# A change to a kernel

A Trainium2 kernel in raw Bass. Each change is traced through the code before it is run; then its result is given, and at the end why.

## The inputs

From the reference program:

~~~python
D_MODEL = 1024
BATCH = 1
SEQ = 256
DEPTH = 2
A_HEADS = 4
A_DK = 64
A_DV = 64
B_HEADS = 8
B_GROUPS = 2
B_HPG = B_HEADS // B_GROUPS
B_DH = 64
C_HEADS = 4
C_DH = 64
MIX_WIDTH = A_HEADS * A_DV + B_HEADS * B_DH + C_HEADS * C_DH
D_FF = 4 * D_MODEL
ROPE_THETA = 500000.0
ROT_DIM = B_DH // 4
EPS = 1e-6
NEG_BIG = -1e30
POS_BIG = 1e30
TINY = 1e-30
HGRN_CHUNK = 64
CMP_BLOCK = 32
CMP_STRIDE = 16
CMP_HIDDEN = 128
SEL_BLOCK = 64
SEL_TOPK = 16
WINDOW = 512
NSA_QBLOCK = 64
FOX_QBLOCK = 128
IN_SPLIT = (
    A_HEADS * A_DK, A_HEADS * A_DK, A_HEADS * A_DV, A_HEADS * A_DV,
    B_HEADS * B_DH,
    B_GROUPS * B_DH, B_GROUPS * B_DH,
    B_GROUPS * B_DH, B_GROUPS * B_DH,
    B_GROUPS * B_DH, B_GROUPS * B_DH,
    3 * B_HEADS,
    C_HEADS * C_DH, C_HEADS * C_DH, C_HEADS * C_DH, C_HEADS,
)
IN_WIDTH = sum(IN_SPLIT)
CTX_LEN = 256
GRID_W = 64
HALF = 0.5
D_FF_2 = 2816
N_ADA = 9
CONV_CH = 384
CONV_K = 31
N_HEADS = 8
Q_LORA = 384
KV_LORA = 256
QK_NOPE = 64
def setup_inputs(seed=0):
    out = dict(first_inputs(seed))
    for name, value in second_inputs(seed + 1).items():
        if name != "x":
            out[name + "_2"] = value
    return out
def setup_inputs(seed=0):
    import zlib
    import numpy as np
    out = dict(_drawn_inputs(seed))
    spreads = {}
    factors = {'norm1_g': 2.701,
     'hgrn_lb_logits': 4.128,
     'hgrn_onorm_g': 7.458,
     'nsa_qn_g': 8.0,
     'nsa_kn_g': 8.0,
     'nsa_cmp_pos': 8.0,
     'fox_qn_g': 8.0,
     'fox_kn_g': 8.0,
     'fox_fb': 54.104,
     'ctx_2': 8.0,
     'c_ctx_2': 3.484,
     'b_ada_2': 5.036,
     'g_ffn1_2': 8.0,
     'g_mix_2': 8.0,
     'b_dw_2': 63.257,
     'ln_g_conv_2': 64.0,
     'ln_b_conv_2': 64.0,
     'b_pw_conv_2': 50.68,
     'g_qnorm_2': 8.0,
     'w_uq_2': 4.855,
     'g_kvnorm_2': 8.0,
     'b_fourier_2': 57.067,
     'b_bgate_2': 41.358,
     'g_ffn2_2': 8.0,
     'g_final_2': 7.745}
    for name, (base, spread) in spreads.items():
        noise = np.random.default_rng([zlib.crc32(name.encode()), seed]).standard_normal(out[name].shape)
        drawn = base * np.exp(spread * noise) if base else spread * noise
        out[name] = jnp.asarray(drawn.astype(out[name].dtype))
    for name, factor in factors.items():
        out[name] = (out[name] * factor).astype(out[name].dtype)
    return out
~~~

## The kernel

This version passes the check below. Parts that the changes do not touch are left out, as marked.

~~~python
from contextlib import ExitStack
import itertools
import numpy as np
import concourse.bass as bass
from concourse import mybir
F32 = mybir.dt.float32
U32 = mybir.dt.uint32
F32R = mybir.dt.float32r
BF16 = mybir.dt.bfloat16
ALU = mybir.AluOpType
ACT = mybir.ActivationFunctionType
AX_X = mybir.AxisListType.X
P = 128
D = 1024
KT = D // P
T = 256
TT = T // P
DEPTH = 2
# ... lines 19 to 21 left out
DH = 64
# ... lines 23 to 25 left out
N_CMP = 15
# ... lines 27 to 29 left out
FF1 = 4 * D // P
FF2 = 22
# ... lines 32 to 37 left out
ROPE = 32
# ... lines 39 to 41 left out
COL_GROUP = 32
COL_GROUPS = 4
class Product:
    def __init__(self, chunk, group, n, tiles, split, split0, own, early, shift):
        self.early, self.shift = early, shift
        self.chunk, self.group, self.n, self.tiles, self.cpg = chunk, group, n, tiles, len(tiles)
        self.split, self.split0, self.own = split, split0, own
        self.both_early = (tiles[:2] == (8, 8) and split == (0, 1)) or (tiles == (8,) and split == (0,) and n > 10)
class Segment:
    def __init__(self, pattern, chunk, times, at):
        self.pattern, self.chunk, self.times, self.at = pattern, chunk, times, at
class Group:
    def __init__(self, m, at, i, per):
        self.m, self.at, self.i, self.per = m, at, i, per
# ... lines 56 to 58 left out
        self.first, self.last = first, last
SLOTS = 4
SLOT_TILES = 8
# ... lines 62 to 73 left out
ADA_FROM = [0] + list(itertools.accumulate(ADA_QUADS))
# ... lines 75 to 78 left out
ALL_ROWS = 72 * DEPTH
ROWS_AT, ROW_STAGES = {}, (("ffn1", 0, FF2), ("ffn1_out", 0, KT), ("mrg_conv", 0, KT), ("mrg_four", 0, KT),
                           ("ffn2", 0, FF2), ("ffn2_out", 0, KT), ("ffn1", 1, FF2),
                           ("ffn1_out", 1, KT))
for name, l, n in ROW_STAGES:
    ROWS_AT[name, l] = sum(ADA_CHUNKS) + sum(x[2] for x in ROW_STAGES[:len(ROWS_AT)])
# ... lines 85 to 90 stand in the diff
def stream_plan():
    plan, chunk, group, split0 = {}, 0, 0, 0
    order = []
    for l in range(DEPTH):
        order += [("in_t", l, 18, (8,), (0,)), ("in_a", l, 7, (8, 8), ()), ("cmp", l, 1, (8,), ()),
                  ("ada", l, ADA_CHUNKS[l], (8,), ()), ("wo", l, 8, (8,), (0,)),
                  ("up", l, FF1, (8,), (0,)), ("down", l, 8, (8,) * 4, (0, 1, 2, 3))]
    for l in range(DEPTH):
        rows = (8,) if l == 0 else ()
        order += [("ffn1", l, FF2, (8, 8, 8), (0, 1)), ("ffn1_out", l, 8, (8, 8, 6, 8), (0, 1, 2)),
                  ("conv_in", l, CT, (8, 8), (0, 1)), ("lat_in", l, 10, (8,), (0,)),
                  ("uq", l, Q_TILES, (3,), ()), ("uk", l, QH // 2, (2,), ()), ("uv", l, 1, (8,), ()),
                  ("mrg_conv", l, 8, (8, 3) + rows, (0,)), ("mrg_four", l, 8, (8, 4) + rows, (0,)),
                  ("mrg_mla", l, 8, (8, 4), (0,)),
                  ("mix_out", l, 8, (8,), (0,)), ("ffn2", l, FF2, (8, 8) + rows, (0, 1)),
                  ("ffn2_out", l, 8, (8, 8, 6) + rows, (0, 1, 2))]
    for name, l, n, tiles, split in order:
        own = {"in_a": 1, "ffn1": 2, "ffn1_out": 3, "ffn2": 2, "ffn2_out": 3, "mrg_conv": 2,
               "mrg_four": 2}.get(name, len(tiles))
        early, shift = AHEAD.get((name, l), AHEAD.get(name, (1, 0)))
        plan[name, l] = Product(chunk, group, n, tiles, split, split0, own, early, shift)
        chunk += n * len(tiles)
# ... lines 113 to 119 left out
def segments():
    out, seen, pos = [], {}, 0
    for lin in PLAN.values():
        pattern = lin.tiles if len(set(lin.tiles)) > 1 else lin.tiles[:1]
        times = lin.n * lin.cpg // len(pattern)
# ... lines 125 to 140 left out
    at, out = 0, {}
# ... lines 142 to 223 left out
        for name, (at, n) in at_of.items():
# ... lines 225 to 229 left out
def pack_params(a):
    rows = {}
# ... lines 232 to 258 left out
        for name, (at, n) in at_of.items():
# ... lines 260 to 263 left out
def tiles(w):
# ... lines 265 to 273 left out
def pack_stream(a):
# ... lines 275 to 298 left out
    rows = np.concatenate([a["w_ada_2"][l].T.reshape(72, P, 8, P) for l in range(DEPTH)], 0)
# ... lines 300 to 356 left out
class Semaphores:
    def __init__(self, sem):
# ... lines 359 to 452 left out
        self.w_hi = sem("w_hi")
        self.w_lo = sem("w_lo")
        self.norm_value = sem("norm_value")
        self.norm_hi = sem("norm_hi")
        self.hid_lo = sem("hid_lo")
        self.split_normed = sem("split_normed")
        self.consts1 = sem("consts1")
        self.mix_hi = sem("mix_hi")
        self.mix_lo = sem("mix_lo")
        self.mrg_lo = sem("mrg_lo")
        self.branch_w = sem("branch_w")
        self.source_hi = sem("source_hi")
# ... lines 465 to 470 stand in the diff
        def sb(name, shape, dt=F32):
            at = free[0]
            free[0] += -(-4 * int(np.prod(shape[1:])) // 32) * 32
            assert free[0] <= nc.sbuf_usable_end, name
            return nc.alloc_sbuf_tensor_at(name, shape, dt, offset=at)
        def sem(name):
            return stack.enter_context(nc.semaphore(name))
        ring_at = free[0]
        ring = [sb(f"ring{n}", [P, SLOT_TILES * P]) for n in range(SLOTS)]
        w_lo = [nc.alloc_sbuf_tensor_at(f"w_lo{n}", [P, SLOT_TILES * P], F32R, offset=ring_at + 4 * SLOT_TILES * P * n)
                for n in range(SLOTS)]
        w_hi = sb("w_hi", [P, SLOTS, SLOT_TILES * P], F32R)
# ... lines 483 to 493 stand in the diff
        hid_lo_b = nc.alloc_sbuf_tensor_at("hid_lo_b", [P, 2, 2 * T], F32R, offset=work_at + 4 * 2048)
        mrg_hi = nc.alloc_sbuf_tensor_at("mrg_hi", [P, KT, 2 * T], F32R, offset=hid_at + 4 * 10 * 2 * T)
        mrg_lo = nc.alloc_sbuf_tensor_at("mrg_lo", [P, KT, 2 * T], F32R, offset=work_at + 4 * 4096)
        means_r = nc.alloc_sbuf_tensor_at("means_r", [P, 2, 2 * T], F32R, offset=work_at + 4 * 3072)
        con0 = sb("con0", [P, CONST_SETS[0][1]])
        con12 = sb("con12", [P, max(CONST_SETS[1][1], CONST_SETS[2][1] + 2 * D)])
        crow = con12[:, CONST_SETS[2][1]:CONST_SETS[2][1] + 2 * D]
        par0 = sb("par0", [P, PARAM_SETS[0][1]])
        par12 = sb("par12", [P, max(PARAM_SETS[1][1], PARAM_SETS[2][1])])
        mods = sb("mods", [P, DEPTH, 2 * 72])
        conds = sb("conds", [P, D])
        small = sb("small", [P, 405])
        sb("masks", [P, P])
        masks_at = free[0] - 4 * P
        mask_parts = nc.alloc_sbuf_tensor_at("mask_parts", [P, 2, P], BF16, offset=masks_at)
        ident_b, causal_b = mask_parts[:, 0, :], mask_parts[:, 1, :]
        sq = work[:, 4096:8192].rearrange("p (m t) -> p m t", t=2 * T)
        bank = [stack.enter_context(nc.psum_tensor(f"bank{b}", [P, 512], F32)) for b in range(8)]
# ... lines 512 to 525 left out
        limit = sum(x.n * x.cpg for x in PLAN.values()) if 2 in blocks else PLAN["ffn1", 0].chunk
# ... lines 527 to 548 left out
        (sm_b, pr_b, pt_b, rstd, lnb, fa_b, _, vtok_b, sg, kc, sga, mix_b, ada_row) = carve(
# ... lines 550 to 572 left out
        tmp2 = sm_b.rearrange("p (u t) -> p u t", u=2)
        tmp3 = pr_b.rearrange("p (u t) -> p u t", u=2)
# ... lines 575 to 591 left out
        used = [sem(f"used{s}") for s in range(SLOTS)]
        drained = [sem(f"drained{p}") for p in range(2)]
        s = Semaphores(sem)
        def turns(eng, lin, tail=0):
# ... lines 596 to 623 left out
        def slot_of(lin, g, c):
            return (lin.chunk + g.at * lin.cpg + c) % SLOTS
        def turn_of(lin, g, c):
            return (lin.chunk + g.at * lin.cpg + c) // SLOTS + g.i * (g.per * lin.cpg // SLOTS)
        def wait_weights(pe, lin, g, c):
            pe.wait_ge(landed[slot_of(lin, g, c)], (turn_of(lin, g, c) + 1) * 16)
        def split_number(lin, g, j):
            return lin.split0 + g.at * len(lin.split) + j + g.i * (g.per * len(lin.split))
        def split_high(act, lin, g, j):
# ... lines 633 to 635 left out
            slot = slot_of(lin, at, c)
            wait_weights(act, lin, at, c)
            w = lin.tiles[c] * P
            act.activation(w_hi[:, slot, 0:w], ring[slot][:, 0:w], ACT.Copy).then_inc(s.w_hi, 1)
        def wait_last(eng, lin):
            chunk = lin.chunk + (lin.n - 1) * lin.cpg + lin.own - 1
            eng.wait_ge(used[chunk % SLOTS], chunk // SLOTS + 1)
        def second_of(lin):
            if len(lin.split) > 1:
                return Group(0, 0, 0, period(lin.cpg)), lin.split[1]
            return Group(1, 1, 0, period(lin.cpg)), lin.split[0]
        def early_splits(split, eng, lin):
            for j in range(1, lin.early):
                split(eng, lin, Group(0, 0, 0, period(lin.cpg)), j)
        def split_low(eng, lin, g, j):
# ... lines 651 to 653 left out
            slot = slot_of(lin, at, c)
            number = split_number(lin, g, j)
            eng.wait_ge(s.w_hi, number + 1)
            w = lin.tiles[c] * P
            eng.tensor_tensor(w_lo[slot][:, 0:w], ring[slot][:, 0:w], w_hi[:, slot, 0:w].bitcast(F32),
                              ALU.subtract).then_inc(s.w_lo, 1)
        def first_split(split, eng, lin):
            split(eng, lin, Group(0, 0, 0, period(lin.cpg)), 0)
        def splits_ahead(split, eng, lin, g, following=None):
            for j in range(1, len(lin.split) + 1):
                split_ahead(split, eng, lin, g, j, following)
        def split_ahead(split, eng, lin, g, j, following=None):
# ... lines 666 to 674 left out
            elif following is not None and (at == 0 or at == 1 and not following.both_early and following.shift):
                split(eng, following, Group(0, 0, 0, period(following.cpg)), at)
        def wait_split(pe, lin, g, c):
            pe.wait_ge(s.w_lo, split_number(lin, g, lin.split.index(c)) + 1)
        def split_product(pe, lin, g, c, dst, wait_part, x_hi, x_lo, start=True, stop=True, order=None, by_row=False):
            wait_split(pe, lin, g, c)
            slot = slot_of(lin, g, c)
            order = order or range(lin.tiles[c])
            def low_pass(k):
                if g.at == 0:
                    wait_part(0, k)
                pe.matmul(dst, w_lo[slot][:, k * P:(k + 1) * P], x_hi(k), start=(start and k == order[0]), stop=False)
            def high_passes(k):
                high = w_hi[:, slot, k * P:(k + 1) * P]
                pe.matmul(dst, high, x_hi(k), start=False, stop=False)
                if g.at == 0:
                    wait_part(1, k)
                return pe.matmul(dst, high, x_lo(k), start=False, stop=(stop and k == order[-1]))
            if by_row and g.at == 0:
                for k in order:
                    low_pass(k)
                    mm = high_passes(k)
            else:
                for k in order:
                    low_pass(k)
# ... lines 700 to 705 stand in the diff
            return lambda k: hn_lo[:, k, 0:w]
        def parity(lin, g):
            return (lin.group + g.at) % 2
        def wait_banks(pe, lin, g):
            before = (lin.group + g.at) // 2 + g.i * (g.per // 2)
            if not (isinstance(before, int) and before == 0):
                pe.wait_ge(drained[parity(lin, g)], before)
        def wait_products(eng, lin, g):
            c = lin.own - 1
            eng.wait_ge(used[slot_of(lin, g, c)], turn_of(lin, g, c) + 1)
        def wait_drained(eng, lin, m):
            n = lin.group + m
            eng.wait_ge(drained[n % 2], n // 2 + 1)
# ... lines 719 to 745 left out
        def ada_pe(pe, l, t):
            for m in ada_started(l, t):
                h = [m < 4 * n for n in ADA_FROM[1:]].index(True)
                q, c = m // 4 - ADA_FROM[h], m % 4
                slot, turn = ada_chunk(m)
# ... lines 751 to 754 left out
                pe.wait_ge(landed[slot], (turn + 1) * 16)
                if m == 0:
                    pe.wait_ge(s.csilu, 1)
                for i in range(2):
                    k = 2 * c + i
                    rows = slice(k % COL_GROUPS * COL_GROUP, (k % COL_GROUPS + 1) * COL_GROUP)
# ... lines 761 to 763 left out
                mm.then_inc(used[slot], 1)
        def ada_act(act, l, t):
            for h in ada_done(l, t - 1):
                slot, turn = ada_chunk(4 * ADA_FROM[h + 1] - 1)
                act.wait_ge(used[slot], turn + 1)
# ... lines 769 to 771 left out
        def ada_dve(dve, l, t):
            for h in ada_done(l, t - 3):
                dve.wait_ge(s.ada_t, h + 1)
                quads, n = slice(ADA_FROM[h], ADA_FROM[h + 1]), 2 * ADA_QUADS[h]
                to = flat_mods.rearrange("p (q j c) -> p j q c", j=4, c=2)[:, :, quads, :]
# ... lines 777 to 782 left out
        def row_dot(dve, lin, g, c, to):
            slot = slot_of(lin, g, c)
# ... lines 785 to 788 left out
            dve.scalar_tensor_tensor(out=ring[slot][:, :], in0=ring[slot][:, :], scalar=1.0, in1=crow[:, D:2 * D],
                                     op0=ALU.mult, op1=ALU.mult, accum_out=to[:, 1:2]).then_inc(used[slot], 1)
# ... lines 791 to 797 left out
        def row_bias(dve, first, last):
            dve.drain()
            to = flat_mods[:, 2 * first:2 * last].rearrange("p (m c) -> p m c", c=2)
# ... lines 801 to 821 left out
        def norm_act(act, n, lin=None, before=None):
# ... lines 823 to 829 left out
            for c in range(w // T):
# ... lines 831 to 834 left out
                act.activation(rstd[:, t], lnb[:, t], ACT.Exp, scale=-0.5).then_inc(s.rstd, 1)
            if n < 2 * DEPTH:
                for k in range(KT):
                    act.wait_ge(s.norm_value, values_before(n) + k + 1)
                    act.activation(hn_hi[:, k, 0:w], sq[:, k, 0:w], ACT.Copy).then_inc(s.norm_hi, 1)
            elif is_split(n):
                l, which = divmod(n - 2 * DEPTH, 3)
                for k in range(KT):
# ... lines 843 to 847 left out
                    last.then_inc(s.norm_hi, 1)
# ... lines 849 to 866 left out
        def norm_low(dve, n, k):
            w = norm_width(n)
            dve.wait_ge(s.norm_hi, KT * n + k + 1)
# ... lines 870 to 875 left out
            last.then_inc(s.split_normed, 1)
# ... lines 877 to 904 left out
        def unit_scores(pe, x):
# ... lines 906 to 908 left out
            if x.kind == "cmp":
                for h in range(QH):
                    rows = slice(h % 2 * DH, h % 2 * DH + DH)
# ... lines 912 to 915 left out
            for hh in range(2):
                rows = slice(hh * DH, hh * DH + DH)
# ... lines 918 to 1083 left out
        def hg_pe(pe, l, k):
            for n in ([0] if k == SLOT_DIAG else []) + hg_step_at(k, 2):
# ... lines 1086 to 1093 left out
                for kt in range(2):
                    for tt in range(1 if far else TT):
                        for hh in range(2):
                            rows = slice(hh * DH, hh * DH + DH)
# ... lines 1098 to 1104 left out
        def hg_out_pe(pe, l):
            pe.wait_ge(s.hg_sc, (l + 1) * HG_STEPS)
            for kt in range(2):
                for hh in range(2):
                    rows, c0 = slice(hh * DH, hh * DH + DH), 128 + (2 * kt + hh) * DH
# ... lines 1110 to 1144 left out
        def hg_grow_dve(dve, l, n):
            dve.drain()
            if n == FAR:
# ... lines 1148 to 1155 left out
                dve.tensor_tensor(e[:, :, 0, :], e[:, :, 0, :], end(1), ALU.add).then_inc(s.hg_g, 1)
# ... lines 1157 to 1230 left out
        MIX_PARTS = (slice(0, 2), slice(2, 6), slice(6, 8))
        def mix_part(k):
            return 1 if k < 2 else 2 if k < 6 else 3
        def mix_high(act, l, part):
            rows = MIX_PARTS[part]
            act.activation(hn_hi[:, rows, 0:T], mixt[:, rows, :], ACT.Copy).then_inc(s.mix_hi, 1)
        def mix_low(dve, l, part):
            rows = MIX_PARTS[part]
            dve.wait_ge(s.mix_hi, 3 * l + part + 1)
            dve.tensor_tensor(hn_lo[:, rows, 0:T], mixt[:, rows, :], hn_hi[:, rows, 0:T].bitcast(F32),
                              ALU.subtract).then_inc(s.mix_lo, 1)
        def input_product(pe, lin, g, c, dst, norm, w):
            def wait_part(part, k):
                if c == 0:
                    pe.wait_ge((s.norm_hi, s.split_normed)[part], KT * norm + k + 1)
            split_product(pe, lin, g, c, dst, wait_part, normed_hi(w), normed_lo(w))
        def first_pair(pe, lin, n, w):
            at = [(Group(0, 0, 0, period(lin.cpg)), 0), second_of(lin)]
# ... lines 1249 to 1255 left out
            slot = [slot_of(lin, *at[c]) for c in range(2)]
            for c in range(2):
                pe.wait_ge(s.w_lo, lin.split0 + c + 1)
            for k in range(KT):
                pe.wait_ge(s.norm_hi, KT * n + k + 1)
                for c in range(2):
                    pe.matmul(dst[c], w_lo[slot[c]][:, k * P:(k + 1) * P], hn_hi[:, k, 0:w],
                              start=(k == 0), stop=False)
                    pe.matmul(dst[c], w_hi[:, slot[c], k * P:(k + 1) * P], hn_hi[:, k, 0:w], start=False, stop=False)
            for c in range(2):
                for k in range(KT):
                    if c == 0:
                        pe.wait_ge(s.split_normed, KT * n + k + 1)
                    mm = pe.matmul(dst[c], w_hi[:, slot[c], k * P:(k + 1) * P], hn_lo[:, k, 0:w],
                                   start=False, stop=(k == KT - 1))
                mm.then_inc(used[slot[c]], 1)
# ... lines 1272 to 1280 left out
        def hid_low(row):
            return hid_lo_a[:, row, :] if row < FF2 - 2 else hid_lo_b[:, row - FF2 + 2, :]
        def hidden_product(pe, lin, g, before, w):
            for c in range(lin.own):
                row = 8 * c
                split_product(pe, lin, g, c, bank[2 * parity(lin, g)][:, 0:w],
                              lambda part, k: pe.wait_ge(s.hid_lo, before + row + k + 1),
                              lambda k: hid_hi[:, row + k, 0:w], lambda k: hid_low(row + k)[:, 0:w],
                              start=(c == 0), stop=(c == lin.own - 1))
        def up_pe(pe, l):
# ... lines 1291 to 1299 stand in the diff
            which, part = divmod(m, 4)
            slot = slot_of(lin, g, c)
            if part == 0:
                pe.wait_ge(s.blocks, 2 * l + which + 1)
                if l:
                    pe.wait_ge(s.ada_out, 2 * l)
            wait_weights(pe, lin, g, c)
            for i in range(8):
                rows = slice(i % COL_GROUPS * COL_GROUP, (i % COL_GROUPS + 1) * COL_GROUP)
                mm = pe.matmul(bank[1 + 2 * which][rows, 0:P], bc_wide[:, which, 8 * part + i, :],
                               ring[slot][:, i * P:(i + 1) * P],
                               start=(part == 0 and i < COL_GROUPS), stop=(part == 3 and i >= COL_GROUPS))
            mm.then_inc(used[slot], 1)
# ... lines 1313 to 1316 left out
        def block1_pe(pe, l):
# ... lines 1318 to 1320 left out
            for m in range(lin.n):
                g = Group(m, m, 0, period(1))
                wait_banks(pe, lin, g)
                split_product(pe, lin, g, 0, bank[2 * parity(lin, g)][:, 0:T],
                              lambda part, k: pe.wait_ge((s.norm_hi, s.split_normed)[part], KT * 2 * l + k + 1),
                              normed_hi(T), normed_lo(T), by_row=True)
# ... lines 1327 to 1332 left out
            for m in range(lin.n):
# ... lines 1334 to 1338 left out
                for tt in range(TT):
                    q = slice(tt * P, (tt + 1) * P)
                    for k in range(KT):
                        mm = pe.matmul(bank[2 * parity(lin, g)][:, q], sq[:, k, q],
                                       ring[slot_of(lin, g, 0)][:, k * P:(k + 1) * P],
                                       start=(k == 0), stop=(k == KT - 1))
                mm.then_inc(used[slot_of(lin, g, 0)], 1)
# ... lines 1346 to 1394 left out
            for m in range(lin.n):
                g = Group(m, m, 0, period(1))
                wait_banks(pe, lin, g)
                split_product(pe, lin, g, 0, bank[2 * parity(lin, g)][:, 0:T],
                              lambda part, k: pe.wait_ge((s.mix_hi, s.mix_lo)[part], 3 * l + mix_part(k)),
                              normed_hi(T), normed_lo(T))
            up_pe(pe, l)
            lin = PLAN["down", l]
# ... lines 1403 to 1412 stand in the diff
            act.activation(cmp_row[:, which, :], bank[1 + 2 * which][:, 0:P], ACT.Copy).then_inc(s.cmp_row, 1)
        def row_gain(n, m):
            return param(f"norm{n % 2 + 1}@{n // 2}")[:, m:m + 1]
        def row_columns(n):
            return slice(n % 2 * T, (n % 2 + 1) * T)
        def row_high(act, n, m):
            act.activation(hn_hi[:, m, row_columns(n)], res[:, m, 0:T], ACT.Identity,
                           scale=row_gain(n, m)).then_inc(s.norm_hi, 1)
        def row_square(act, l, m):
            if m >= 2:
                act.wait_ge(s.squares, squares_before(2 * l + 1) + m - 1)
            act.activation(tmp3[:, m % 2, T:2 * T], res[:, m, 0:T], ACT.Square).then_inc(s.row_sq, 1)
# ... lines 1425 to 1431 left out
        def row_low(dve, n, m):
            dve.wait_ge(s.norm_hi, KT * n + m + 1)
            dve.scalar_tensor_tensor(out=hn_lo[:, m, row_columns(n)], in0=res[:, m, 0:T], scalar=row_gain(n, m),
                                     in1=hn_hi[:, m, row_columns(n)].bitcast(F32), op0=ALU.mult,
                                     op1=ALU.subtract).then_inc(s.split_normed, 1)
        def row_sum(dve, l, m):
            dve.wait_ge(s.row_sq, KT * l + m + 1)
            dve.tensor_tensor(sumsq[:, 0:T], sumsq[:, 0:T], tmp3[:, m % 2, T:2 * T], ALU.add).then_inc(s.squares, 1)
        def out_dve(dve, l):
# ... lines 1441 to 1444 left out
            for m in range(lin.n):
# ... lines 1446 to 1451 left out
                dve.tensor_tensor(res[:, m, 0:T], bank[2 * parity(lin, g)][:, 0:T], res[:, m, 0:T],
                                  ALU.add).then_inc(drained[parity(lin, g)], 1)
# ... lines 1454 to 1458 left out
        def late_act(act, l):
            act.wait_ge(s.mean_sq, streams_before(2 * l + 1) + 1)
            act.activation(lnb[:, 0:T], mean_bank(0), ACT.Ln, bias=eps_col)
            act.drain()
            act.activation(lnb[:, T:2 * T], lnb[:, 0:T], ACT.Exp, scale=-1.0).then_inc(s.rstd, 1)
        def input_rstd(act, l):
            act.wait_ge(s.mean_sq, streams_before(2 * l) + 1)
            act.activation(lnb[:, 0:T], mean_bank(0), ACT.Ln, bias=eps_col)
            act.drain()
            act.activation(rstd[:, 0:T], lnb[:, 0:T], ACT.Exp, scale=-0.5).then_inc(s.rstd, 1)
        def block1_act(act, l):
# ... lines 1470 to 1491 left out
            act.activation(sq_b, proj_b[:, 4 * T:14 * T], ACT.Square).then_inc(s.hn_sq, 1)
            wait_all_drained(act, lin)
            lin = PLAN["in_a", l]
            for m in range(lin.n):
                g = Group(m, m, 0, period(2))
                wait_products(act, lin, g)
                act.activation(vtok[:, :, m * P:(m + 1) * P],
                               bank[2 * parity(lin, g)][:, 0:T].rearrange("p (t c) -> p t c", t=TT),
                               ACT.Copy).then_inc(drained[parity(lin, g)], 1)
# ... lines 1501 to 1523 left out
            act.activation(ee, bank[6][:, :], ACT.Square).then_inc(s.hg_osq, 1)
# ... lines 1525 to 1534 left out
            act.activation(krot, bank[4][:, 0:2 * N_CMP], ACT.Square).then_inc(s.kc_sq, 1)
# ... lines 1536 to 1556 left out
                act.dma_start(res[:, :, T:2 * T], ctx_cm).then_inc(s.ctx_in, 16)
            if l == DEPTH - 1 and 2 in blocks:
                act.wait_ge(s.split_normed, KT * 2 * DEPTH)
                act.dma_start(con12[:, 0:CONST_SETS[2][1]], consts[2]).then_inc(s.consts2, 16)
                act.dma_start(par12[:, 0:PARAM_SETS[2][1]], params[2]).then_inc(s.consts2, 16)
                act.dma_start(crow, params[3]).then_inc(s.crow_in, 16)
# ... lines 1563 to 1575 stand in the diff
                        late_act(act, l)
            lin = PLAN["down", l]
            if l < DEPTH - 1:
                following = after_down(l)
                for m in range(lin.n):
                    splits_ahead(split_high, act, lin, Group(m, m, 0, period(lin.cpg)), following)
# ... lines 1582 to 1596 left out
        def input_scaled(dve, l, m):
# ... lines 1598 to 1602 left out
            dve.tensor_tensor(proj[:, m, :], bank[2 * parity(lin, g)][:, 0:T], rstd[:, 0:T],
                              ALU.mult).then_inc(drained[parity(lin, g)], 1)
        def square(dve, k, c0, c1):
            dve.tensor_tensor(pr_b[:, c0:c1], res[:, k, c0:c1], res[:, k, c0:c1], ALU.mult)
            dve.drain()
            return dve.tensor_tensor(sumsq[:, c0:c1], sumsq[:, c0:c1], pr_b[:, c0:c1], ALU.add)
# ... lines 1609 to 1613 left out
        def down_to_residual(dve, l, context=False):
# ... lines 1615 to 1617 left out
            dve.drain()
            dve.wait_ge(s.rstd, streams_before(2 * l + 1) + 1)
            for m in range(lin.n):
                g = Group(m, m, 0, period(lin.cpg))
                q = parity(lin, g)
                split_following(dve, lin, g, following)
# ... lines 1624 to 1631 stand in the diff
                if context and not is_last(g):
                    square(dve, g.m, T, 2 * T)
                dve.drain()
                if is_last(g):
                    for c in range(2 if context else 1):
                        square_last(dve, c)
# ... lines 1638 to 1648 left out
        def bounds_dve(dve):
# ... lines 1650 to 1655 left out
            dve.tensor_tensor(lb_u[:, 0:2], lb[:, 0:2], lb[:, 2:4], ALU.add)
# ... lines 1657 to 1663 left out
            dve.tensor_tensor(lb_t[:, 2:4], lb[:, 0:2], lb[:, 2:4], ALU.add)
# ... lines 1665 to 1667 left out
            dve.tensor_scalar(lb_u[:, 0:4], lb_t[:, 0:4], -1.0, 1.0, ALU.mult, ALU.add)
            dve.drain()
        def key_rotation_dve(dve, l, g, straight, turned):
# ... lines 1671 to 1677 left out
            dve.tensor_tensor(kd[:, g, :, :], kd[:, g, :, :], tmp, ALU.add).then_inc(s.rope, 1)
            dve.drain()
        def block1_dve(dve, l):
# ... lines 1681 to 1726 left out
            for u in range(2):
# ... lines 1728 to 1731 left out
                dve.tensor_tensor(qr[:, 2 * u:2 * u + 2, :], qr[:, 2 * u:2 * u + 2, :], tmp,
                                  ALU.add).then_inc(s.rope, 1)
# ... lines 1734 to 1757 left out
            dve.tensor_tensor(kcb, kcb, krot, ALU.add).then_inc(s.kc_done, 1)
            mix_low(dve, l, 0)
            attention_dve(dve, l, units_block1(l))
            first_split(split_low, dve, PLAN["wo", l])
            mix_low(dve, l, 1)
            mix_low(dve, l, 2)
# ... lines 1764 to 1776 stand in the diff
            if last:
                dve.wait_ge(s.ctx_in, 16)
                if 2 in blocks:
                    dve.wait_ge(s.consts2, 32)
                    dve.drain()
# ... lines 1782 to 1785 left out
        def block1_pool(pool, l):
# ... lines 1787 to 1795 left out
            for w in range(2):
                wait_drained(pool, PLAN["in_t", l], 14 + w)
                for g in range(2):
                    rows = slice(g * DH, g * DH + DH)
                    for h in range(2):
                        src = proj[rows, 14 + w, 16 * h:16 * h + 16 * N_CMP].rearrange("p (n l) -> p l n", l=16)
                        add = pos[rows, w, 16 * h:16 * h + 16].unsqueeze(2).broadcast_to([DH, 16, N_CMP])
                        last = pool.tensor_tensor(bc[rows, w, 16 * h:16 * h + 16, g, :], src, add, ALU.add)
# ... lines 1804 to 1934 left out
        def gated_add(dve, l, lin, which, w, following, w_next):
# ... lines 1936 to 1939 left out
            for g in turns(dve, lin, tail=2):
# ... lines 1941 to 1945 left out
                if is_last(g):
                    for c in range(w // T):
# ... lines 1948 to 1951 left out
                        if c == w // T - 1:
                            last.then_inc(drained[parity(lin, g)], 1)
# ... lines 1954 to 1961 left out
                last.then_inc(drained[parity(lin, g)], 1)
# ... lines 1963 to 1988 left out
        def ffn_act(act, l, which):
# ... lines 1990 to 1995 left out
            for g, prev in turns_behind(act, lin):
                if g is not None:
                    split_ahead(split_high, act, lin, g, 1, out)
                if prev is not None:
                    q = parity(lin, prev)
                    act.wait_ge(used[slot_of(lin, prev, 0)], turn_of(lin, prev, 0) + 1)
# ... lines 2002 to 2014 left out
        def ffn_dve(dve, l, which):
# ... lines 2016 to 2020 left out
            for g, prev in turns_behind(dve, lin):
                if g is not None:
                    split_ahead(split_low, dve, lin, g, 1, out)
                if prev is not None:
                    wait_products(dve, lin, prev)
                    dve.wait_ge(s.silu, prev.m + (before + 1))
                    q = parity(lin, prev)
                    dve.tensor_tensor(tmp3[:, q, 0:w], bank[2 * q + 1][:, 0:w], tmp2[:, q, 0:w],
                                      ALU.mult).then_inc(drained[q], 1)
# ... lines 2030 to 2123 left out
        def branch_pe(pe, l, b, g):
# ... lines 2125 to 2129 left out
            slot, dst = slot_of(lin, g, 1), bank[2 * parity(lin, g)][:, 0:w]
# ... lines 2131 to 2141 left out
            mm.then_inc(used[slot], 1)
        def branch_weights(pool, l, b, m):
            lin = PLAN[BRANCHES[b][0], l]
            g, w = Group(m, m, 0, period(lin.cpg)), BRANCHES[b][1] * P
            slot = slot_of(lin, g, 1)
# ... lines 2147 to 2203 left out
        def branch_act(act, l, b, g):
# ... lines 2205 to 2209 left out
            act.wait_ge(used[slot_of(lin, g, 0)], turn_of(lin, g, 0) + 1)
# ... lines 2211 to 2215 left out
        def branch_dve(dve, l, b, g):
# ... lines 2217 to 2231 left out
            if b == 0:
                one.then_inc(drained[q], 1)
            else:
                dve.drain()
                dve.tensor_tensor(mrg[:, g.m, 0:w], mrg[:, g.m, 0:w], tmp4[q][:, 0:w],
                                  ALU.add).then_inc(drained[q], 1)
# ... lines 2238 to 2246 left out
        def key_pair(copy, eng, l, m, *how):
# ... lines 2248 to 2252 left out
            last.then_inc(drained[parity(lin, g)], 1)
        def block2_pe(pe, l):
# ... lines 2255 to 2270 left out
            for m in range(lin.n):
# ... lines 2272 to 2277 left out
                mm.then_inc(used[slot_of(lin, g, 0)], 1)
# ... lines 2279 to 2290 left out
            for m in range(lin.n):
# ... lines 2292 to 2297 left out
                mm.then_inc(used[slot_of(lin, g, 0)], 1)
# ... lines 2299 to 2306 left out
            for g in turns(pe, lin):
# ... lines 2308 to 2319 left out
                mm.then_inc(used[slot_of(lin, g, 0)], 1)
# ... lines 2321 to 2338 left out
            for g in turns(pe, lin):
                wait_banks(pe, lin, g)
                split_product(pe, lin, g, 0, bank[2 * parity(lin, g)][:, 0:w],
                              lambda part, k: pe.wait_ge(s.mrg_lo, KT * l + k + 1),
                              lambda k: mrg_hi[:, k, 0:w], lambda k: mrg_lo[:, k, 0:w], by_row=True)
            ffn_pe(pe, l, 2)
        def block2_act(act, l):
# ... lines 2346 to 2357 left out
            for g in range(lin.n):
# ... lines 2359 to 2362 left out
                act.activation(z[:, g.m, 0:wg], bank[2 * parity(lin, g)][:, 0:wg],
                               ACT.Copy).then_inc(drained[parity(lin, g)], 1)
                if g.m == 5:
                    act.drain()
                    act.activation(q2[:, 3:6, 0:w], z[:, 3:6, 0:w], ACT.Square)
                    act.activation(q2[:, 6:8, :], z[:, 0:2, :], ACT.Square).then_inc(s.c_sq, 1)
# ... lines 2369 to 2371 left out
            for m in range(lin.n):
# ... lines 2373 to 2385 left out
                last.then_inc(drained[parity(lin, g)], 1)
# ... lines 2387 to 2389 left out
            act.activation(cvq[:, :, 0:w], cvo[:, :, 0:w], ACT.Square).then_inc(s.ln_sq, 1)
# ... lines 2391 to 2438 left out
        def block2_dve(dve, l):
# ... lines 2440 to 2445 left out
            for g in turns(dve, lin, tail=2):
# ... lines 2447 to 2449 left out
                dve.tensor_tensor(cvp[:, g.m, 0:seqs(l), PAD:PAD + T], both(bank[2 * parity(lin, g)], w),
                                  both(tmp2[:, parity(lin, g), :], w), ALU.mult).then_inc(drained[parity(lin, g)], 1)
# ... lines 2452 to 2478 left out
            dve.tensor_tensor(z[:, 2, 0:T], z[:, 2, 0:T], tmp3[:, 0, 0:T], ALU.add).then_inc(s.kr_done, 1)
            dve.drain()
            for u in range(ROPE_TILES):
# ... lines 2482 to 2485 left out
                for j in range(ROPES):
                    rows = slice(ROPE * j, ROPE * (j + 1))
# ... lines 2488 to 2525 left out
        def _(sp):
            sp.dma_start(res[:, 0:KT // 2, 0:T], x_cm[:, 0:KT // 2, :]).then_inc(s.x_in, 16)
            for seg in SEGMENTS:
# ... lines 2529 to 2533 left out
                def load(k, at, i):
                    for c, w in enumerate(seg.pattern):
                        chunk = seg.chunk + at * n_pat + c
                        slot, turn = chunk % SLOTS, chunk // SLOTS + i * (per * n_pat // SLOTS)
                        if not (isinstance(turn, int) and turn == 0):
                            sp.wait_ge(used[slot], turn)
# ... lines 2540 to 2544 left out
                        sp.dma_start(ring[slot][:, 0:w * P], streams[w][number]).then_inc(landed[slot], 16)
# ... lines 2546 to 2617 left out
        def _(pool):
# ... lines 2619 to 2621 left out
            if 2 in blocks:
                for l in range(DEPTH):
                    pad_pool(pool, l)
                    if seqs(l) > 1:
                        pool.wait_ge(s.w_lo, PLAN["lat_in", l].split0)
# ... lines 2627 to 2649 left out
~~~

## The check

Each version is built for the chip and then run in the instruction-level simulator with its race detector on. The run must end, and the outputs must be finite and agree with the reference within bounds. A version can fail by a data race, a semaphore race, a deadlock, NaN or inf, wrong values, a read of memory that it has not written, or a refusal by the build. The simulator fills memory that was never written with NaN and refuses most reads of bytes that still belong to an earlier tile. The race detector takes semaphore waits and drains, with what follows from them, as order. Queue order serves between TensorE's matmuls and transposes, except in the row-tile case below; on another engine it does not order a compute instruction's write after an earlier compute instruction's read, whatever the distance. It also counts as data races, when nothing orders them, two engines on one PSUM bank and 32-partition quadrant, reads included; two matmuls from different row tiles of one tiling mode into one bank and quadrant; and two Pool instructions in which different Q7 cores both read or both write the same 16 partitions, the cores being counted from each operand's start partition. A wait on an engine's compute instruction covers its earlier compute instructions. Most reads of SBUF or PSUM bytes last written under another tensor's name are refused, padding included.

## Change 1, to the kernel above

~~~diff
--- before.py
+++ after.py
@@ -85,6 +85,7 @@
 assert ROWS_AT["ffn1_out", 1] + KT - 2 == ALL_ROWS
 FIRST_ROWS = 5
 VALUES_AT = 6
+UP_PITCH = FF2 * 2 + 4608 // T
 AHEAD = {"in_t": (3, 1), "up": (3, 1), "down": (2, 1), ("ffn1", 0): (2, 0), ("ffn2", 0): (2, 0), ("conv_in", 0): (2, 0),
          ("ffn1", 1): (2, 0), ("conv_in", 1): (2, 0), ("ffn2", 1): (3, 1),
          ("ffn2_out", 1): (2, 1)}
@@ -465,6 +466,7 @@
         self.source_lo = sem("source_lo")
         self.up_v = sem("up_v")
         self.up_lo = sem("up_lo")
+        self.up_sum = sem("up_sum")
 def kernel_program(nc, streams, consts, params, x_cm, ctx_cm, out_cm, blocks=(1, 2)):
     with ExitStack() as stack:
         free = [-(-nc.sbuf_base // 32) * 32]
@@ -483,11 +485,13 @@
         res = sb("res", [P, KT, 2 * T])
         hn_hi = sb("hn_hi", [P, KT, 2 * T], F32R)
         hn_lo = sb("hn_lo", [P, KT, 2 * T], F32R)
+        hn_both = nc.alloc_sbuf_tensor_at("hn_both", [P, 2, KT, 2 * T], F32R, offset=free[0] - 4 * 2 * KT * 2 * T)
         hid = sb("hid", [P, FF2 * 2 * T])
         hid_at = free[0] - 4 * FF2 * 2 * T
         work_at = free[0]
         work = sb("work", [P, 14336])
         up_hi = nc.alloc_sbuf_tensor_at("up_hi", [P, FF1, T], F32R, offset=hid_at)
+        up_both = nc.alloc_sbuf_tensor_at("up_both", [P, 2, UP_PITCH, T], F32R, offset=hid_at)
         up_lo = nc.alloc_sbuf_tensor_at("up_lo", [P, FF1, T], F32R, offset=work_at + 4 * 4608)
         hid_hi = nc.alloc_sbuf_tensor_at("hid_hi", [P, FF2, 2 * T], F32R, offset=hid_at)
         hid_lo_a = nc.alloc_sbuf_tensor_at("hid_lo_a", [P, FF2 - 2, 2 * T], F32R, offset=work_at + 4 * 4096)
@@ -700,6 +704,30 @@
                 for k in order:
                     mm = high_passes(k)
             mm.then_inc(used[slot_of(lin, g, c)], 1)
+        def joined_product(pe, lin, g, c, wait_part, x_hi, x_both, start=True, stop=True, half=0):
+            wait_split(pe, lin, g, c)
+            slot, to = slot_of(lin, g, c), bank[2 * parity(lin, g) + half]
+            rows = lin.tiles[c]
+            def low_pass(k):
+                if g.at == 0:
+                    wait_part(0, k)
+                return pe.matmul(to[:, 0:T], w_lo[slot][:, k * P:(k + 1) * P], x_hi(k), start=False,
+                                 stop=(stop and k == rows - 1))
+            def high_pass(k):
+                if g.at == 0:
+                    wait_part(1, k)
+                pe.matmul(to.rearrange("p (u t) -> p u t", u=2), w_hi[:, slot, k * P:(k + 1) * P], x_both(k),
+                          start=(start and k == 0), stop=(stop and k == rows - 1))
+            if g.at == 0:
+                for k in range(rows):
+                    high_pass(k)
+                    mm = low_pass(k)
+            else:
+                for k in range(rows):
+                    high_pass(k)
+                for k in range(rows):
+                    mm = low_pass(k)
+            mm.then_inc(used[slot], 1)
         def normed_hi(w):
             return lambda k: hn_hi[:, k, 0:w]
         def normed_lo(w):
@@ -1291,9 +1319,9 @@
             lin, n = PLAN["up", l], 2 * l + 1
             for g in turns(pe, lin):
                 wait_banks(pe, lin, g)
-                split_product(pe, lin, g, 0, bank[2 * parity(lin, g)][:, 0:T],
-                              lambda part, k: pe.wait_ge((s.norm_hi, s.split_normed)[part], KT * n + k + 1),
-                              lambda k: hn_hi[:, k, T:2 * T], lambda k: hn_lo[:, k, T:2 * T], by_row=True)
+                joined_product(pe, lin, g, 0,
+                               lambda part, k: pe.wait_ge((s.norm_hi, s.split_normed)[part], KT * n + k + 1),
+                               lambda k: hn_hi[:, k, T:2 * T], lambda k: hn_both[:, :, k, T:2 * T])
                 if isinstance(g.m, int) and g.m == 1:
                     norm_pe(pe, n)
         def compress_pe(pe, l, m, lin, g, c):
@@ -1403,10 +1431,10 @@
             for g in turns(pe, lin):
                 wait_banks(pe, lin, g)
                 for c in range(lin.cpg):
-                    split_product(pe, lin, g, c, bank[2 * parity(lin, g)][:, 0:T],
-                                  lambda part, k: pe.wait_ge(s.up_lo, FF1 * l + 8 * c + k + 1),
-                                  lambda k: up_hi[:, 8 * c + k, :], lambda k: up_lo[:, 8 * c + k, :],
-                                  start=(c == 0), stop=(c == lin.cpg - 1))
+                    joined_product(pe, lin, g, c,
+                                   lambda part, k: pe.wait_ge(s.up_lo, FF1 * l + 8 * c + k + 1),
+                                   lambda k: up_hi[:, 8 * c + k, :], lambda k: up_both[:, :, 8 * c + k, :],
+                                   start=(c == 0), stop=(c == lin.cpg - 1))
         def compress_row(act, l, which, lin, g, c):
             slot = slot_of(lin, g, c)
             act.wait_ge(used[slot], turn_of(lin, g, c) + 1)
@@ -1563,13 +1591,14 @@
             lin = PLAN["up", l]
             for g, prev in turns_behind(act, lin):
                 if prev is not None:
-                    wait_products(act, lin, prev)
+                    act.wait_ge(s.up_sum, prev.m + (FF1 * l + 1))
                     q = parity(lin, prev)
-                    act.activation(tmp2[:, q, 0:T], bank[2 * q][:, 0:T], ACT.Relu).then_inc(drained[q], 1)
+                    act.activation(tmp2[:, q, T:2 * T], tmp2[:, q, 0:T], ACT.Relu).then_inc(drained[q], 1)
                     act.drain()
                     if not (isinstance(prev.m, int) and prev.m < 2):
                         act.wait_ge(s.up_lo, prev.m + (FF1 * l - 1))
-                    act.activation(tmp3[:, q, 0:T], tmp2[:, q, 0:T], ACT.Square).then_inc(s.up_v, 1)
+                    act.activation(tmp3[:, q, 0:T], tmp2[:, q, T:2 * T], ACT.Square)
+                    act.activation(up_hi[:, prev.m, :], tmp2[:, q, T:2 * T], ACT.Square).then_inc(s.up_v, 1)
                 if g is not None:
                     splits_ahead(split_high, act, lin, g, PLAN["down", l])
                     if isinstance(g.m, int) and g.m == 3:
@@ -1624,8 +1653,10 @@
                 if l < DEPTH - 1 and g.m:
                     row_low(dve, 2 * l + 2, g.m - 1)
                 wait_products(dve, lin, g)
-                dve.tensor_tensor(tmp2[:, q, 0:T], bank[2 * q][:, 0:T], lnb[:, T:2 * T],
-                                  ALU.mult).then_inc(drained[q], 1)
+                dve.tensor_tensor(tmp2[:, q, 0:T], bank[2 * q][:, 0:T], bank[2 * q][:, T:2 * T],
+                                  ALU.add).then_inc(drained[q], 1)
+                dve.drain()
+                dve.tensor_tensor(tmp2[:, q, 0:T], tmp2[:, q, 0:T], lnb[:, T:2 * T], ALU.mult)
                 dve.drain()
                 dve.tensor_tensor(res[:, g.m, 0:T], tmp2[:, q, 0:T], res[:, g.m, 0:T],
                                   ALU.add).then_inc(s.res_row, 1)
@@ -1764,13 +1795,16 @@
             out_dve(dve, l)
             lin = PLAN["up", l]
             for g, prev in turns_behind(dve, lin):
+                if prev is not None:
+                    q = parity(lin, prev)
+                    wait_products(dve, lin, prev)
+                    dve.tensor_tensor(tmp2[:, q, 0:T], bank[2 * q][:, 0:T], bank[2 * q][:, T:2 * T],
+                                      ALU.add).then_inc(s.up_sum, 1)
                 if g is not None:
                     splits_ahead(split_low, dve, lin, g, PLAN["down", l])
                 if prev is not None:
                     q = parity(lin, prev)
                     dve.wait_ge(s.up_v, prev.m + (FF1 * l + 1))
-                    dve.tensor_copy(up_hi[:, prev.m, :], tmp3[:, q, 0:T])
-                    dve.drain()
                     dve.tensor_tensor(up_lo[:, prev.m, :], tmp3[:, q, 0:T], up_hi[:, prev.m, :].bitcast(F32),
                                       ALU.subtract).then_inc(s.up_lo, 1)
             last = l == DEPTH - 1
~~~

### Trace

1. The hunks in order.
- `UP_PITCH = FF2 * 2 + 4608 // T`: a new constant.
- `up_sum`: a new semaphore.
- `hn_both`: an alias laid over hn_hi and hn_lo. `up_both`: an alias laid from hid over work.
- `joined_product`: one 512-column high pass plus a 256-column low pass, into one bank.
- `up_pe` and the down product call it with the aliases as moving operand.
- Up ACT: waits on `up_sum`, puts Relu into tmp2 columns T:2T, and writes both tmp3 and up_hi.
- `down_to_residual`: adds the two halves of a bank, then multiplies by lnb.
- Up DVE: adds the two bank halves into tmp2, and drops the copy to up_hi and its drain.

2. Geometry of the aliases. hn_hi and hn_lo are each [128, 8, 512] fp32-sized, so 16384 bytes per partition, a multiple of 32, and adjacent. The offset `free[0] - 4 * 2 * KT * 2 * T` is free minus 32768, the start of hn_hi. hn_both[:, 0] is hn_hi and hn_both[:, 1] is hn_lo.
For the other, hid holds 22·512 = 11264 words, and up_lo starts at word 11264 + 4608 = 15872. UP_PITCH is 44 + 18 = 62, and 62·256 = 15872. up_both[:, 1, k] is therefore up_lo[:, k].
The declared tensor is 2·15872 = 31744 words against hid plus work of 25600, so its declaration overhangs con0 and beyond by 6144 words. Accessed rows stop at k = 31, word 15872 + 8192 = 24064, inside work. The addresses are right. The operand steps are 4096 and 15872 elements, under the 32768 that fails the 16-bit step field.

3. Accumulation in `joined_product`. At g.at = 0, k = 0: the high pass has start true over 512 columns, clears the bank's bits and writes halves 0 and 1. The low pass, start False, adds onto columns 0:256, whose bits are now set. At k = 7 both close. For down with c = 0..3, only c = 0, k = 0 starts. In the other branch all eight high passes come before the low ones, and low k = 0 still finds set bits. The result is half 0 = low·hi + high·hi and half 1 = high·lo, so the sum wanted is half 0 + half 1. A high pass marked stop followed by more adds is harmless, because the Trainium skill's PSUM page states that `last_mm` has no effect. Accumulation is sound, and 512 fp32 fill exactly one bank.

4. Who writes the bytes that the aliases read? In up, the moving operand is `lambda k: hn_both[:, :, k, T:2 * T]`. The writers of those bytes are `act.activation(hn_hi[:, m, row_columns(n)], ...)` and `dve.scalar_tensor_tensor(out=hn_lo[:, m, row_columns(n)], ...)`. For l = 0, n = 1, row_columns is 256:512, the columns read. Both write under the names hn_hi and hn_lo. No printed line writes `hn_both`, and it first appears in this diff.
The check refuses most reads of bytes last written under another tensor's name. Could hn_both be a view like `sq = work[...]`? No: it is made by `nc.alloc_sbuf_tensor_at("hn_both", ...)`, a tensor of its own, as w_lo is over ring. The ring/w_lo pair shows the contrast: w_lo is written as w_lo and read as w_lo. Block 1 of layer 0, m = 0, k = 0 of up reaches this read: after wait_split and `wait_part(1, 0)`, `x_both(0)` reads bytes last written as hn_hi and hn_lo. This is met on every schedule.

5. The down product repeats it. `up_both[:, :, 8 * c + k, :]` reads what `act.activation(up_hi[:, prev.m, :], ...)` and `dve.tensor_tensor(up_lo[:, prev.m, :], ...)` wrote. Nothing writes up_both. It comes later than step 4.

6. Operands of the new DVE adds: `dve.tensor_tensor(tmp2[:, q, 0:T], bank[2 * q][:, 0:T], bank[2 * q][:, T:2 * T], ALU.add)` takes two tensor inputs from PSUM. The Trainium skill's PSUM page says a VectorE instruction may take at most one, and that trn2 reads the second as zeros with no error reported. On the chip the high·lo term would be lost. Whether the builder refuses it, the Trainium skill does not say, so this is a second fault whose form is open. In run order it is behind step 4, as the add follows `wait_products`, which needs the matmuls finished. The same line in `down_to_residual` follows later still.

7. Order in up. Could ACT and DVE wait on each other? DVE at prev = 0 waits for used, adds, raises up_sum to 1, does its low splits, then waits up_v ≥ 1. ACT waits up_sum ≥ 1, Relu, drain, two Squares with up_v on the second, then the high splits that DVE's low splits need. PE's product 0 uses early splits, so the chain moves. At prev = 2, ACT waits up_lo ≥ 1, which DVE gave after up_v = 1, in its earlier trip. At m = 31, l = 1, up_sum must reach 64: 32 increments per layer. No cycle.

8. Reuse under that order. tmp2[:, q, 0:T] is rewritten for m = 2 after DVE waited up_v ≥ 1, which covers the Relu of m = 0. ACT raises drained after waiting on up_sum, so PE's rewrite of the bank follows the DVE read. The dropped copy and drain are replaced by up_v on the second Square, which also covers the tmp3 write, so `up_lo` reads ordered bytes. The tmp2 columns T:2T are rewritten by Relu of m = 2 after Squares of m = 0; `up_lo` comes after that Relu, but both Squares were completed before DVE passed up_v ≥ 1 and raised up_sum to 3. That closes it.

9. In down, the add is followed by a drain, the multiply by another, and then the residual add; drained goes up on the add, the last PSUM read. The chain closes. The mean bank's number is left out, so its overlap with columns T:2T is not judged.

10. Weighing: the certain fault on the printed rules is the read through `hn_both` of bytes written as hn_hi and hn_lo, in the first up product of layer 0. Two PSUM inputs on DVE are a second fault; they would come first only if the build itself turned them away. The forecast is a refused read in the first `joined_product`.

Verdict before the run: it reads memory that it has not written, or goes out of bounds (chance of passing: 4 in 100).

### Result

The version was refused by the build.

~~~text
AssertionError: tensor_tensor: in0 and in1 cannot both be in PSUM; an instruction reads at most one non-scalar input from PSUM (copy one to SBUF first)
  line 2681, in kernel: kernel_program(nc, streams, consts, params, x_cm, ctx_cm, out_cm)
  line 2626, in kernel_program: @block.vector
  line 2639, in _: block1_dve(dve, l)
  line 1801, in block1_dve: dve.tensor_tensor(tmp2[:, q, 0:T], bank[2 * q][:, 0:T], bank[2 * q][:, T:2 * T],
~~~

## Trying a fix

Step 6 found this fault: line 1801 of the message is the new add in `block1_dve`, with in0 and in1 both in `bank[2 * q]`. The add in `down_to_residual` repeats it. One half can pass through SBUF; the name mismatches of steps 4 and 5 also need mending.

~~~diff
--- before.py
+++ after.py
@@ -484,14 +484,12 @@
         w_hi = sb("w_hi", [P, SLOTS, SLOT_TILES * P], F32R)
         res = sb("res", [P, KT, 2 * T])
-        hn_hi = sb("hn_hi", [P, KT, 2 * T], F32R)
-        hn_lo = sb("hn_lo", [P, KT, 2 * T], F32R)
-        hn_both = nc.alloc_sbuf_tensor_at("hn_both", [P, 2, KT, 2 * T], F32R, offset=free[0] - 4 * 2 * KT * 2 * T)
+        hn_both = sb("hn_both", [P, 2, KT, 2 * T], F32R)
+        hn_hi, hn_lo = hn_both[:, 0, :, :], hn_both[:, 1, :, :]
         hid = sb("hid", [P, FF2 * 2 * T])
         hid_at = free[0] - 4 * FF2 * 2 * T
         work_at = free[0]
         work = sb("work", [P, 14336])
-        up_hi = nc.alloc_sbuf_tensor_at("up_hi", [P, FF1, T], F32R, offset=hid_at)
         up_both = nc.alloc_sbuf_tensor_at("up_both", [P, 2, UP_PITCH, T], F32R, offset=hid_at)
-        up_lo = nc.alloc_sbuf_tensor_at("up_lo", [P, FF1, T], F32R, offset=work_at + 4 * 4608)
+        up_hi, up_lo = up_both[:, 0, 0:FF1, :], up_both[:, 1, 0:FF1, :]
         hid_hi = nc.alloc_sbuf_tensor_at("hid_hi", [P, FF2, 2 * T], F32R, offset=hid_at)
         hid_lo_a = nc.alloc_sbuf_tensor_at("hid_lo_a", [P, FF2 - 2, 2 * T], F32R, offset=work_at + 4 * 4096)
@@ -1654,5 +1652,7 @@
                     row_low(dve, 2 * l + 2, g.m - 1)
                 wait_products(dve, lin, g)
-                dve.tensor_tensor(tmp2[:, q, 0:T], bank[2 * q][:, 0:T], bank[2 * q][:, T:2 * T],
+                dve.tensor_copy(tmp2[:, q, 0:T], bank[2 * q][:, T:2 * T])
+                dve.drain()
+                dve.tensor_tensor(tmp2[:, q, 0:T], bank[2 * q][:, 0:T], tmp2[:, q, 0:T],
                                   ALU.add).then_inc(drained[q], 1)
                 dve.drain()
@@ -1799,5 +1799,7 @@
                     q = parity(lin, prev)
                     wait_products(dve, lin, prev)
-                    dve.tensor_tensor(tmp2[:, q, 0:T], bank[2 * q][:, 0:T], bank[2 * q][:, T:2 * T],
+                    dve.tensor_copy(tmp2[:, q, 0:T], bank[2 * q][:, T:2 * T])
+                    dve.drain()
+                    dve.tensor_tensor(tmp2[:, q, 0:T], bank[2 * q][:, 0:T], tmp2[:, q, 0:T],
                                       ALU.add).then_inc(s.up_sum, 1)
                 if g is not None:
~~~

Each add now has one PSUM input, and a drain orders the copied half before it. The copy sits behind the waits that already guarded the add's output. Views of `hn_both` and `up_both` give writers and readers one name, at unchanged addresses and with no extra space. The risks are a left-out line that needs a tensor rather than a view, and an unseen order behind ACT's new writes to `up_hi` and tmp2 columns T:2T. Success is more likely than not. Chance of passing: 66 in 100.

The patched version stopped with an error in the simulator.

~~~text
RuntimeError: I-2676: start=False matmul into bank2 outside an open accumulation group in that PSUM bank (none started, already stopped, or the data belongs to another group): missing start=True?
~~~

### A second try, on top of the first

The first fault is gone; another that it hid now shows. The message names a matmul with start=False into bank2 outside an open group. In `joined_product`, `high_pass` has stop true at k = rows - 1 when the last chunk is in hand. At g.at = 0, `low_pass(7)` follows that stop; otherwise all eight low passes do. Each has start=False, so it adds to a group already stopped. The diff's placing of stop set this off; bank2 is the bank of parity 1. Step 3 called such a stop harmless, which holds for the chip but not for this check. A repair can let one matmul close the group after every addition. The last high pass, which spans the bank, goes last and closes it, in both branches and for both callers.

~~~diff
--- before.py
+++ after.py
@@ -710,20 +710,21 @@
                 if g.at == 0:
                     wait_part(0, k)
-                return pe.matmul(to[:, 0:T], w_lo[slot][:, k * P:(k + 1) * P], x_hi(k), start=False,
-                                 stop=(stop and k == rows - 1))
+                pe.matmul(to[:, 0:T], w_lo[slot][:, k * P:(k + 1) * P], x_hi(k), start=False, stop=False)
             def high_pass(k):
                 if g.at == 0:
                     wait_part(1, k)
-                pe.matmul(to.rearrange("p (u t) -> p u t", u=2), w_hi[:, slot, k * P:(k + 1) * P], x_both(k),
-                          start=(start and k == 0), stop=(stop and k == rows - 1))
+                return pe.matmul(to.rearrange("p (u t) -> p u t", u=2), w_hi[:, slot, k * P:(k + 1) * P], x_both(k),
+                                 start=(start and k == 0), stop=(stop and k == rows - 1))
             if g.at == 0:
-                for k in range(rows):
+                for k in range(rows - 1):
                     high_pass(k)
-                    mm = low_pass(k)
+                    low_pass(k)
+                low_pass(rows - 1)
             else:
-                for k in range(rows):
+                for k in range(rows - 1):
                     high_pass(k)
                 for k in range(rows):
-                    mm = low_pass(k)
+                    low_pass(k)
+            mm = high_pass(rows - 1)
             mm.then_inc(used[slot], 1)
         def normed_hi(w):
~~~

The first high pass still opens all 512 columns, each low pass adds inside the open group, and the last high pass closes the whole width. `used` is raised on that final matmul, so its count and cover stand. Every pass keeps its wait, and both callers have rows = 8, so opening and closing passes differ. What remains is a race or a value fault behind this message, above all around ACT's writes to tmp2 and `up_hi`. Chance of passing: 72 in 100.

The patched version passed the check.

The pass confirms that one PSUM input per add builds, and that closing each group with its last high pass satisfies the simulator. The first try removes the second PSUM input. The second meets a demand of the simulator only, as the early stop would not have spoiled the sums on the chip. The joined passes stay, and the version was not run on a chip. It gives up adding the halves in one instruction: each add gains a copy and a drain.

## Why change 1 failed

The deciding rule is the one on the PSUM page of the Trainium skill: a VectorE instruction takes at most one tensor input from PSUM. The builder applies it when the instruction is traced. Before the change, `split_product` summed all three products into one range of columns, so ACT's Relu and the multiply by `lnb` each read one PSUM operand.

The second fault has another rule: in the simulator, a matmul with start=False in `joined_product` must fall inside an accumulation group of that bank that is open, so the matmul marked stop has to be the last that adds there. `split_product` kept it by putting stop on the last `x_lo` pass. On the chip, by the same page, `last_mm` has no observable effect, so that order alone would not have spoiled the sums.

The trace in hindsight. Step 6 quoted the very line and the one-input rule, then called it "a second fault whose form is open" and ranked it by run order behind step 4. What was left unweighed is that the operand rule concerns one instruction as written, and both operands are plainly `bank[2 * q]`; the check lists a refusal by the build among the failures, and a build refusal precedes any simulated read. Step 10 even states that condition, then forecasts the refused read of step 4.

Step 3 judged the early stop by the chip alone and called it harmless. The check runs in the simulator, which refused it.

Step 4's claim, the read through `hn_both` of bytes written as `hn_hi` and `hn_lo`, was not put to the test. The first try made them views of one tensor before any version was simulated, and did the same for step 5 and `up_both`. The patched version passes with those views, which does not show that they were needed.

To carry over. When a change gives a VectorE instruction a new operand in PSUM, check that it has at most one PSUM tensor input, whether or not the operands share a bank; rank an illegal operand ahead of any fault that needs the program to run. When it reorders the matmuls of a group, check that the one marked stop is still the last that adds.
